# A change to a kernel

A Trainium2 kernel in raw Bass. Each change is traced through the code before it is run; then its result is given, and at the end why.

## The inputs

From the reference program:

~~~python
D_MODEL = 1024
BATCH = 1
SEQ = 1024
DEPTH = 1
D_MIX = D_MODEL
RET_WIDTH = D_MIX // 2
RET_HEADS = 4
RET_HEAD_DIM = RET_WIDTH // RET_HEADS
RET_CHUNK = 128
ROPE_BASE = 10000.0
SSM_WIDTH = D_MIX - RET_WIDTH
SSM_GROUP = 16
SSM_GROUPS = SSM_WIDTH // SSM_GROUP
SSM_STATE = 64
DT_MIN = 1e-3
DT_MAX = 1e-1
D_FF = 4 * D_MODEL
NORM_EPS = 1e-6
IN_COLS = 4 * RET_WIDTH + SSM_WIDTH
_first_inputs = first_inputs
CTX_LEN = 256
GRID_W = 64
D_SSM = D_MODEL
SSM_HEADDIM = 64
SSM_HEADS = D_SSM // SSM_HEADDIM
SSM_GROUPS_2 = 2
D_STATE = 128
D_CONV = 5
CHUNK = 128
D_POOL = D_MODEL
POOL_WINDOWS = (2, 4, 8, 16)
POOL_GROUP = D_POOL // len(POOL_WINDOWS)
D_MIX_2 = D_SSM + D_POOL
D_XBC = D_SSM + 2 * SSM_GROUPS_2 * D_STATE
D_IN_PROJ = D_SSM + D_XBC + 2 * SSM_HEADS + D_POOL
D_FF_2 = 4 * D_MODEL
EPS = 1e-6
IN_SPLITS = (D_SSM, D_SSM + D_XBC, D_SSM + D_XBC + 2 * SSM_HEADS)
_first_inputs_2 = second_inputs
_narrow_inputs = second_inputs
_drawn_inputs = setup_inputs
def setup_inputs(seed=0):
    out = dict(first_inputs(seed))
    for name, value in second_inputs(seed + 1).items():
        if name != "x":
            out[name + "_2"] = value
    return out
def setup_inputs(seed=0):
    import zlib
    import numpy as np
    out = dict(_drawn_inputs(seed))
    spreads = {}
    factors = {}
    for name, (base, spread) in spreads.items():
        noise = np.random.default_rng([zlib.crc32(name.encode()), seed]).standard_normal(out[name].shape)
        drawn = base * np.exp(spread * noise) if base else spread * noise
        out[name] = __import__('jax').numpy.asarray(drawn.astype(out[name].dtype))
    for name, factor in factors.items():
        out[name] = (out[name] * factor).astype(out[name].dtype)
    return out
~~~

## The kernel

This version passes the check below. Parts that the changes do not touch are left out, as marked.

~~~python
import math
from contextlib import ExitStack
import numpy as np
import concourse.bass as bass
from concourse import mybir
# ... lines 6 to 11 stand in the diff
SEQ = 1024
KT = D_MODEL // P
NC = SEQ // P
HALF = 512
LINE = 64
# ... lines 17 to 22 left out
GROUP_CH = 16
STEP = P // GROUP_CH
# ... lines 25 to 27 left out
GT = GPT // 2
D_FF = 4096
HID = 4
# ... lines 31 to 33 left out
CTX = 256
CC = CTX // P
TOK2 = CTX + SEQ
SSM_HEADS = 16
HDIM = 64
NGRP = 2
HPG = SSM_HEADS // NGRP
XBC_TILES = 12
TAPS = 5
GRID_W = 64
ROWS = SEQ // GRID_W
WINDOWS = (2, 4, 8, 16)
EDGE = max(WINDOWS) // 2
# ... lines 47 to 71 left out
IDENT, CENTER, TRI_LE, TRI_GE, TRI_GT, TRI_LT = range(6)
# ... lines 73 to 76 left out
MLP_TILES = (MLP_STEPS + 2) * STEP_TILES
ADA_TILES = 48
XBC_END = P1_TILES + P2_TILES + MLP_TILES + XBC_TILES
# ... lines 80 to 85 left out
    def link(self, ins):
        self.n += 1
        ins.then_inc(self.sem, 1)
        self.eng.wait_ge(self.sem, self.base + self.n)
# ... lines 90 to 98 left out
def bc(ap, dim, n):
    ap = ap.unsqueeze(dim)
    shape = list(ap.shape)
    shape[dim] = n
    return ap.broadcast_to(shape)
class Kit:
    pass
def placed(nc, ctx, k, names=""):
    at = [k.low_at]
    def sb(name, shape, dt=F32, high=False):
        size = -(-4 * math.prod(shape[1:]) // LINE) * LINE
        if high or at[0] + size > k.low_at + LOW_BYTES:
            sb.at = nc.sbuf_base
            return ctx.enter_context(nc.sbuf_tensor(name + names, shape, dt))
        sb.at, at[0] = at[0], at[0] + size
        return nc.alloc_sbuf_tensor_at(name + names, shape, dt, offset=sb.at)
    return sb
def open_kit(nc, ctx, d):
    k = Kit()
    def sb(name, shape, dt=F32):
        return ctx.enter_context(nc.sbuf_tensor(name, shape, dt))
    def sem(name):
        return ctx.enter_context(nc.semaphore(name))
    k.wstream = d.wstream
    k.ps = ctx.enter_context(nc.psum_tensor("ps", [P, 8, HALF], F32))
    k.w_raw = sb("w_raw", [P, 2, KT * P])
    k.mats = sb("mats", [P, 6, P])
    k.vecs = sb("vecs", [P, VEC_COLS])
    k.zeros = sb("zeros", [P, 1])
    k.mean_col, k.head_col, k.eps = sb("mean_col", [P, 1]), sb("head_col", [P, 1]), sb("eps", [P, 1])
    k.fold_col = sb("fold_col", [P, 1])
    k.c_silu = sb("c_silu", [P, KT, 2])
    k.ada_w = sb("ada_w", [P, KT * P])
# ... lines 132 to 142 left out
    k.pair_free = [sem("pair_free0"), sem("pair_free1")]
# ... lines 144 to 172 left out
        ins = pe.matmul(o, w_lo, a_hi[:, c], start=False, stop=last)
    return ins
def tile_products(pe, k, s, hi, lo, outs, kts=KT, at=0, kt0=0, opens=True, closes=True):
    for kt in range(kts):
        c = slice(at + kt * P, at + (kt + 1) * P)
        ins = products(pe, k.w_hi[:, s, c], k.w_lo[:, s, c], hi[:, kt0 + kt, :], lo[:, kt0 + kt, :], outs,
                       opens and kt == 0, closes and kt == kts - 1)
# ... lines 180 to 182 left out
def gemm(pe, k, n, s, uses, hi, lo, outs=None):
    pe.wait_ge(k.w_split, n + 1)
    pe.wait_ge(k.pair_free[s], uses)
    tile_products(pe, k, s, hi, lo, outs or both_halves(k, s)).then_inc(k.tile_done, 1)
def phase1(nc, k, d):
    with ExitStack() as ctx:
        sb = placed(nc, ctx, k)
        def sem(name):
            return ctx.enter_context(nc.semaphore(name))
# ... lines 192 to 204 left out
        hs = sb("hs", [P, 2, GT, STEP, GROUP_CH])
# ... lines 206 to 238 left out
        X = [k.ps[:, 4:6, :], k.ps[:, 6:8, :]]
        Xf = [x.rearrange("p a b -> p (a b)") for x in X]
        pair = [k.ps[:, 2 * s:2 * s + 2, :].rearrange("p a b -> p (a b)") for s in range(2)]
# ... lines 242 to 248 left out
        def _(sp):
# ... lines 250 to 259 left out
            sp.dma_start(k.mats[:, :, :], d.mats.rearrange("m p c -> p m c")).then_inc(const_in, 16)
# ... lines 261 to 464 left out
        def _(act):
            def step_sizes(i):
                act.wait_ge(prm_in, 16 * (i + 1))
                act.activation(sm[:, 0, :], prm[:, PRM["ldt"][0]:PRM["ldt"][1]], ACT.Exp).then_inc(dt_ready, 1)
            def parameters_act(i):
                act.wait_ge(mag_ready, i + 1)
                act.activation(sm[:, 3, :], sm[:, 2, :], ACT.Exp).then_inc(exps_ready, 1)
                act.activation(sm[:, 4, :], sm[:, 2, :], ACT.Exp, scale=float(STEP)).then_inc(exps_ready, 1)
# ... lines 473 to 489 left out
            act.activation(yc[:, :], Xf[0], ACT.Copy).then_inc(x_parts, 1)
# ... lines 491 to 605 left out
        def _(dve):
            ch = Chain(dve, dve_chain)
            tt, ts, stt = dve.tensor_tensor, dve.tensor_scalar, dve.scalar_tensor_tensor
# ... lines 609 to 801 left out
            def weights(i):
# ... lines 803 to 882 left out
def signals(nc, ctx, stage, names):
    return {n: ctx.enter_context(nc.semaphore(f"{stage}_{n}")) for n in names.split()}
# ... lines 885 to 892 left out
    def __init__(self, nc, ctx, name, k, w, gain, following=None, loads=False):
# ... lines 894 to 971 left out
        w, cols = self.w, half_of(h)
# ... lines 973 to 979 left out
        w, cols = self.w, slice(h * HC, (h + 1) * HC)
# ... lines 981 to 985 left out
        k, w, cols = self.k, self.w, half_of(h)
# ... lines 987 to 998 left out
        w, bias, cols = self.w, self.following[1], half_of(h)
# ... lines 1000 to 1007 left out
        k, w, cols = self.k, self.w, half_of(h)
# ... lines 1009 to 1049 left out
        ins = tile_products(pe, k, q, hi, lo, [(k.ps[:, 2 * q + h, :], half_of(h))], kts=KT // 2, at=part * (KT // 2) * P,
                            kt0=kt0, opens=part == 0, closes=part == 1)
# ... lines 1052 to 1134 left out
def phase2(nc, ctx, k, d, w, turn):
# ... lines 1136 to 1139 left out
    X, Xf = aux(k)
    pair = [k.ps[:, 2 * q:2 * q + 2, :].rearrange("p a b -> p (a b)") for q in range(2)]
# ... lines 1142 to 1182 left out
    def scalar(act):
        def high(t):
            act.activation(w.a_hi[:, t, :], ret[t][:, :], ACT.Copy).then_inc(s["mhi"], 1)
# ... lines 1186 to 1190 left out
        def out(i):
            q = i % 2
            act.wait_ge(k.pair_free[q], base // 2 + i // 2 + 1)
            act.activation(w.g_hi[:, i, :], w.mix[:, q, :], ACT.Copy).then_inc(s["yhi"], 1)
# ... lines 1195 to 1201 left out
        act.activation(yc[:, :], Xf[1], ACT.Copy).then_inc(s["centred"], 1)
# ... lines 1203 to 1212 left out
        def take(m, h):
            n, q = out0 + h * KT + m, m % 2
            act.wait_ge(k.tile_done, n + 1)
            act.activation(w.mix[:, m, half_of(h)], k.ps[:, 2 * q + h, :], ACT.Copy).then_inc(k.pair_free[q], 1)
# ... lines 1217 to 1219 left out
    def vector(dve):
        tt = dve.tensor_tensor
# ... lines 1222 to 1224 left out
        def glu(i):
# ... lines 1226 to 1230 left out
            tt(w.mix[:, q, :], pair[q], w.acc[:, :], ALU.mult).then_inc(k.pair_free[q], 1)
# ... lines 1232 to 1259 left out
        ch.link(dve.scalar_tensor_tensor(out=k.mod[:, m, :], in0=k.md[:, first:first + KT, who], scalar=1.0,
                                         in1=k.vecs[:, slice(*VEC[norm])], op0=ALU.add, op1=ALU.mult))
# ... lines 1262 to 1265 left out
def mlp_phase(nc, ctx, k, d, w, base, name, before, turn, ada=False, out=None, ahead=False):
# ... lines 1267 to 1269 left out
    if ada:
        ada_rows = w.place("ada_rows", [P, 3, P])
        ada_sum = w.place("ada_sum", [P, HID, 3, P])
        ada_w = [k.ada_w, w.place("ada_w", [P, KT * P])]
    xs = [ctx.enter_context(nc.semaphore(f"{name}_aux_free{q}")) for q in range(2)]
    rows_done, ada_done = (ctx.enter_context(nc.semaphore(f"{name}_{n}")) for n in ("ada_rows_done", "ada_done"))
    X, Xf = aux(k)
    pair = [k.ps[:, 2 * q:2 * q + 2, :].rearrange("p a b -> p (a b)") for q in range(2)]
# ... lines 1278 to 1309 left out
    def tensor(pe):
# ... lines 1311 to 1336 left out
        def half_step(first, h, other):
            n0, g0 = tile_base(first, h), hidden_uses(first, h)
            cols = half_of(h)
            for t in range(HID):
                n, q = n0 + t, t % 2
                outs = [(k.ps[:, 2 * q + h, :], cols)]
# ... lines 1343 to 1406 left out
    def scalar(act):
# ... lines 1408 to 1410 left out
        def rows_summed(i):
            act.wait_ge(rows_done, i)
            act.activation(ada_rows[:, :, :].rearrange("p m c -> p (m c)"), X[0][:, 0, 0:3 * P], ACT.Copy,
                           scale=float(D_MODEL)).then_inc(xs[0], 1)
# ... lines 1415 to 1427 left out
        def half_step(first, h, other, own):
# ... lines 1429 to 1438 left out
            def high(t):
                act.wait_ge(s["square"], g0 + t + 1)
                act.activation(w.g_hi[:, t, cols], w.tmp[:, t % 2, cols], ACT.Copy).then_inc(s["hhi"], 1)
# ... lines 1442 to 1492 left out
        def step(i, sums):
            n = BODY + i * per
            for t in range(HID):
                act.wait_ge(k.tile_done, n + t + 1)
                act.wait_ge(s["hlo"], i * HID + (2 * HID + max(t - 1, 0)))
                act.activation(w.tmp[:, t % 2, :], pair[t % 2], ACT.Relu).then_inc(k.pair_free[t % 2], 1)
                if sums:
                    modulations_summed(i, t)
                act.wait_ge(s["square"], i * HID + (2 * HID + t + 1))
                act.activation(w.g_hi[:, t, :], w.tmp[:, t % 2, :], ACT.Copy).then_inc(s["hhi"], 1)
# ... lines 1503 to 1521 left out
    def vector(dve):
        ch = Chain(dve, s["chain"])
        tt = dve.tensor_tensor
        def half_step(first, h, other, own):
# ... lines 1526 to 1528 left out
            def square(t):
                dve.wait_ge(k.pair_free[t % 2], (n0 + t) // 2 + 1)
                tmp = w.tmp[:, t % 2, cols]
                tt(tmp, tmp, tmp, ALU.mult).then_inc(s["square"], 1)
# ... lines 1533 to 1592 left out
        def weighted(i, t, who, at, first_sum):
            done = at * KT if at < HID else HID * KT + (at - HID) * 2 * KT
            dve.wait_ge(ada_in[at % 2], i * (ROUND_TILES // 2 * 16) + (at // 2 + 1) * 16)
            for kt in range(KT):
                for c in range(who):
                    sums, weights = ada_sum[:, t, first_sum + c, :], ada_w[at % 2][:, kt * P:(kt + 1) * P]
# ... lines 1599 to 1605 left out
        def step(i, sums):
            n = BODY + i * per
            for t in range(HID):
                dve.wait_ge(k.pair_free[t % 2], BODY // 2 + i * (per // 2) + t // 2 + 1)
                tt(w.tmp[:, t % 2, :], w.tmp[:, t % 2, :], w.tmp[:, t % 2, :], ALU.mult).then_inc(s["square"], 1)
# ... lines 1611 to 1617 left out
            for t in range(HID):
# ... lines 1619 to 1622 left out
                tt(w.mix[:, 2 * t, :], w.mix[:, 2 * t, :], pair[q], ALU.add).then_inc(k.pair_free[q], 1)
# ... lines 1624 to 1638 left out
ALL_C = NC + CC
XS0 = 4
PAD = TAPS // 2
RAW_X, RAW_C = 0, SEQ + 2 * PAD
RAW_COLS = TOK2 + 4 * PAD
# ... lines 1644 to 1646 left out
SC_FORE, SC_REAR, SC_HEAD, SC_T, SC_S = 0, P, 2 * P, 2 * P + 16, 2 * P + 17
SCAN_COLS = 2 * P + 19
# ... lines 1649 to 1651 left out
    pass
def open_scan(nc, ctx, k):
    v = Scan()
    v.place = sb = placed(nc, ctx, k)
    v.a_hi, v.a_lo = k.a_hi, k.a_lo
# ... lines 1657 to 1667 stand in the diff
        def sb(n, shape, dt=F32):
            return ctx.enter_context(nc.sbuf_tensor(n, shape, dt))
        regions = [k.ps[:, 3 * q:3 * q + 3, :].rearrange("p a b -> p (a b)") for q in range(2)]
        c_hi, c_lo = sb("hc_hi", [P, KT, CTX], F32R), sb("hc_lo", [P, KT, CTX], F32R)
        raw = sb("raw4", [P, RAW_COLS])
        dt, dta = sb("dt", [P, ALL_C, 32]), sb("dta", [P, ALL_C, 32])
        sums = sb("sums4", [P, NC, 2, 2, 2, SSM_HEADS], F32R)
        cv = sb("cv4", [P, 2, CONV_COLS])
        wdt_raw = k.ada_w[:, 0:KT * 32]
        WDT = KT * 32
        wdt_hi, wdt_lo = sb("wdt_hi", [P, WDT + 96], F32R), sb("wdt_lo", [P, WDT + 96], F32R)
# ... lines 1679 to 1684 stand in the diff
        acc = raw[:, 0:CTX]
# ... lines 1686 to 1692 stand in the diff
        t_done, t_free = [s["t_done0"], s["t_done1"]], [s["t_free0"], s["t_free1"]]
        ident = k.mats[:, IDENT, :]
        block = ctx.enter_context(nc.Block())
        @block.sync
        def _(sp):
            sp.dma_start(cx, d.ctxT).then_inc(s["x_in"], 16)
            sp.dma_start(v.rows[:, :], d.head_rows).then_inc(s["const"], 16)
            sp.dma_start(v.consts[:, :], d.scan_consts).then_inc(s["scan_in"], 16)
            sp.dma_start(wdt_raw, d.w_dt.rearrange("p t h -> p (t h)")).then_inc(s["const"], 16)
            stream_load(sp, k, B0 + 4, XBC_END + 4)
        @block.gpsimd
        def _(pool):
            stream_split(pool, k, B0 + 2, XBC_END + 2)
        @block.tensor
        def _(pe):
            def token_part(n, q, uses, halves=(0, 1)):
# ... lines 1709 to 1711 left out
                outs = [(regions[q][:, h * HALF:(h + 1) * HALF], slice(h * HALF, (h + 1) * HALF)) for h in halves]
# ... lines 1713 to 1766 left out
            token_part(n + XS0, 0, n // 2 + XS0 // 2)
            pe.wait_ge(s["dta_ready"], 1)
            pe.matmul(k.ps[:, 6, 0:160], k.mats[:, TRI_LE, :], dta[:, :, 0:16], start=True, stop=True)
            pe.matmul(k.ps[:, 6, 160:320], k.mats[:, TRI_GE, :], dta[:, :, 16:32], start=True, stop=True)\
              .then_inc(s["acs_mm"], 1)
            pe.matmul(k.ps[:, 7, 0:320], k.mean_col[:, 0:1].broadcast_to([P, P]), dta[:, :, :].rearrange("p c h -> p (c h)"),
                      start=True, stop=True).then_inc(s["tot_mm"], 1)
            context_part(0).then_inc(k.tile_done, 1)
            pe.wait_ge(s["evac_ready"], 3)
            for q in range(2):
                pe.wait_ge(s["silu"], 2 * (q + 1))
                transposes(0, q, v.bc[:, q, :], False)
            def value_transposes(j):
                for q in range(2):
# ... lines 1781 to 1786 stand in the diff
                tile(n + XS0 + 3 + 2 * j, 1, n // 2 + XS0 // 2 + 1 + j)
            gemm(pe, k, XBC_END, 0, XBC_END // 2, v.a_hi, v.a_lo)
            pe.wait_ge(s["sums_ready"], 1)
            pe.wait_ge(k.pair_free[1], XBC_END // 2)
            for c in range(NC):
                ins = pe.transpose(regions[1][:, c * P:(c + 1) * P],
                                   sums[:, c, :, :, :, :].bitcast(F32).rearrange("p d a b h -> p (d a b h)"), ident)
            ins.then_inc(s["sums_rows"], 1)
            value_transposes(PAIRS - 1)
        @block.scalar
        def _(act):
# ... lines 1798 to 1800 left out
            act.activation(wdt_hi[:, 0:WDT], wdt_raw, ACT.Copy).then_inc(s["wdt_hi"], 1)
# ... lines 1802 to 1807 left out
            def raw_out(n, q, j2, context=True):
                x0, split = RAW_X + PAD, SEQ if context else SEQ // 2
                act.wait_ge(k.tile_done, n + 1)
                act.wait_ge(s["conv"], j2)
                act.activation(raw[:, x0:x0 + split], regions[q][:, 0:split], ACT.Copy).then_inc(s["raw_ready"], 1)
                act.wait_ge(s["raw_ready"], j2 + 1)
# ... lines 1814 to 1819 left out
            def silu_out(j2, q, x_out, c_out):
                act.wait_ge(s["conv"], j2 + 1)
                act.activation(x_out, cv[:, q, 0:SEQ], ACT.Silu).then_inc(s["silu"], 1)
                act.activation(c_out, cv[:, q, CV_C:CV_C + CTX], ACT.Silu).then_inc(s["silu"], 1)
            def token_rows(j, q, cols):
                for m, (c0, c1) in enumerate(((0, 4), (4, 8), (8, 10))):
                    b = (3 * q + m) % 2
                    act.wait_ge(t_done[b], 3 * j + (3 * q + m) // 2 + 1)
                    act.activation(v.tok[:, c0:c1, cols], k.ps[:, 6 + b, 0:(c1 - c0) * P]
                                   .rearrange("p (c n) -> p c n", n=P), ACT.Copy).then_inc(t_free[b], 1)
            act.wait_ge(s["padded"], 1)
            def first_silu(i):
                silu_out(i, i % 2, v.bc[:, i, 0:SEQ], v.bc[:, i, SEQ:TOK2])
            def output_silu(i):
                half = SEQ // 2
                act.wait_ge(s["conv"], i + 1)
                for h in range(2):
                    act.activation(v.bc[:, i, h * half:(h + 1) * half], cv[:, i % 2, h * half:(h + 1) * half], ACT.Silu)\
                       .then_inc(s["silu"], 1)
# ... lines 1839 to 1845 left out
            act.activation(dt_rows[:, SEQ:TOK2], dt_ctx, ACT.Copy).then_inc(s["dt_rows"], 1)
            first_silu(1)
            act.wait_ge(s["dt_abs"], 1)
            act.activation(spl[:, 1, :], spl[:, 1, :], ACT.Exp).then_inc(s["dt_exp"], 1)
            act.activation(v.rows[:, 32:64], v.rows[:, 32:64], ACT.Exp).then_inc(s["a_exp"], 1)
            raw_out(B0 + 2, 0, 2, False)
            act.wait_ge(s["dt_done"], 1)
            act.activation(v.e_acs[:, :, :], v.acs[:, :, :], ACT.Exp).then_inc(s["evac_ready"], 1)
            act.activation(v.w_st[:, :, :], v.w_st[:, :, :], ACT.Exp).then_inc(s["evac_ready"], 1)
            act.activation(v.e_tot[:, :, :].rearrange("p c h -> p (c h)"), k.ps[:, 7, 0:320], ACT.Exp, scale=1.0 * D_MODEL)\
               .then_inc(s["evac_ready"], 1)
# ... lines 1857 to 1874 left out
            act.activation(inv_dt, log_dt, ACT.Exp, scale=-1.0).then_inc(s["log_out"], 1)
# ... lines 1876 to 1880 left out
        def _(dve):
            ch = Chain(dve, s["chain"])
            tt, ts, stt = dve.tensor_tensor, dve.tensor_scalar, dve.scalar_tensor_tensor
# ... lines 1884 to 1890 left out
            tt(wdt_lo[:, 0:WDT], wdt_raw, wdt_hi[:, 0:WDT].bitcast(F32), ALU.subtract).then_inc(s["wdt_ready"], 1)
# ... lines 1892 to 1908 left out
            dve.memset(raw[:, :], 0.0).then_inc(s["padded"], 1)
            def steps():
# ... lines 1911 to 1916 left out
                stt(out=e, in0=x, scalar=-1.0, in1=x, op0=ALU.mult, op1=ALU.min).then_inc(s["dt_abs"], 1)
# ... lines 1918 to 1932 left out
                tt(dta[:, :, :], dt[:, :, :], bc(v.rows[:, 32:64], 1, ALL_C), ALU.mult).then_inc(s["chain"], 1)
                ch.n += 1
                dve.wait_ge(s["chain"], ch.n)
                ts(dta[:, :, :], dta[:, :, :], -1.0, None, ALU.mult).then_inc(s["dta_ready"], 1)
            def convolve(i, q, tap, bias, evacuated, cols=CONV_COLS):
                out = cv[:, q, 0:cols]
                dve.wait_ge(s["raw_ready"], i + 1)
# ... lines 1940 to 1945 left out
                ins.then_inc(s["conv"], 1)
            w0, b0 = VEC["conv_w"][0], VEC["conv_b"][0]
            def first_tiles(i):
                if i >= 2:
                    dve.wait_ge(s["silu"], 2 * (i - 1))
                convolve(i, i % 2, lambda m: k.vecs[:, w0 + TAPS * i + m:w0 + TAPS * i + m + 1],
                         k.vecs[:, b0 + i:b0 + i + 1], B0 // 2 + i // 2 + 1, CONV_COLS if i < NGRP else SEQ)
            dve.wait_ge(s["padded"], 1)
# ... lines 1954 to 1961 left out
            stt(out=v.w_st[:, :, :], in0=k.ps[:, 7, 0:320].rearrange("p (c h) -> p c h", h=32), scalar=1.0 * D_MODEL,
                in1=v.acs[:, :, :], op0=ALU.mult, op1=ALU.subtract).then_inc(s["dt_done"], 1)
            first_tiles(2)
            dve.wait_ge(s["evac_ready"], 2)
# ... lines 1966 to 1971 stand in the diff
                    i = XS0 + 2 * j + q
                    dve.wait_ge(s["silu"], 2 * (i - 1))
                    dve.wait_ge(t_done[q], 3 * j + 2 + q)
                    convolve(i, q, lambda m, i=i: k.vecs[:, bass.ds(i * TAPS + (w0 + m), 1)],
                             k.vecs[:, bass.ds(i + b0, 1)], B0 // 2 + XS0 // 2 + 1 + j)
# ... lines 1977 to 1983 left out
            ch.mark(split_sums(0, by_direction(v.acs[:, 0:NC, :])))
            dve.wait_ge(s["log_out"], 2)
            ch.link(tt(inv_dt, inv_dt, dt[:, 0:NC, :], ALU.mult))
            ch.link(stt(out=log_dt, in0=inv_dt, scalar=-1.0, in1=log_dt, op0=ALU.add, op1=ALU.add))
# ... lines 1988 to 2000 stand in the diff
        def sb(n, shape, dt=F32):
            return ctx.enter_context(nc.sbuf_tensor(n, shape, dt))
        def over(n, tile):
            return nc.alloc_sbuf_tensor_at(n, [P, SEQ], F32, offset=k.a_at + tile * SEQ * 4)
        state, y_even, xw = (sb(n, [P, SEQ]) for n in ("state5", "y5", "xw5"))
        big = sb("big5", [P, 4, SEQ])
        pad = sb("pad5", [P, ROWS * (GRID_W + 2 * EDGE)])
        spare = v.tok[:, NC:ALL_C, :].rearrange("p a b -> p (a b)")
        state_f = v.bc[:, :, SEQ:TOK2]
        u_pad = big[:, 0:2, :].rearrange("p a (r c) -> p (a r) c", c=GRID_W)
        u_mid = u_pad[:, EDGE:EDGE + ROWS, :]
        back_tmp = big[:, 2, :]
        area = big[:, 3, :].rearrange("p (r c) -> p r c", r=ROWS)
        sums_r = spare[:, 0:(ROWS + 2 * EDGE) * GRID_W].rearrange("p (r c) -> p r c", c=GRID_W)
        sums_c = spare[:, 0:ROWS * (GRID_W + 2 * EDGE)].rearrange("p (r c) -> p r c", r=ROWS)
        c_pad = pad[:, :].rearrange("p (r c) -> p r c", r=ROWS)
        pooled = c_pad[:, :, EDGE:EDGE + GRID_W]
# ... lines 2018 to 2028 stand in the diff
        y_in, y_out = [s["y_in0"], s["y_in1"]], [s["y_out0"], s["y_out1"]]
        X, Xf = aux(k)
# ... lines 2031 to 2038 stand in the diff
        def heads(ap):
            return ap.rearrange("p (h n) -> p h n", h=SSM_HEADS)
        def values(c):
            return heads(v.tok[:, c, VAL:VAL + D_MODEL])
        def per_head(buf, c, r, n=HDIM):
            return bc(buf[:, c, SSM_HEADS * r:SSM_HEADS * (r + 1)], 2, n)
        @block.sync
        def _(sp):
            stream_load(sp, k, XBC_END + 4, UZ_END + 4)
# ... lines 2048 to 2061 left out
        def _(pool):
            pool.memset(big[:, 0:2, :], 0.0).then_inc(s["cleared"], 1)
            pool.memset(pad[:, :], 0.0).then_inc(s["cleared"], 1)
            stream_split(pool, k, XBC_END + 2, UZ_END + 2)
        @block.tensor
        def _(pe):
# ... lines 2068 to 2072 left out
            def ctx_states(first, cs):
                for m, c in enumerate(cs):
                    pe.wait_ge(s["xw_ready"], first + m + 1)
                    pe.wait_ge(x_free[m], first // 2)
                    add_state(X[m], c, ctx_values[first + m])
            def off(q, c):
                for g in range(NGRP):
                    ins = pe.matmul(X[q][:, g, :], v.bc[:, NGRP + g, c * P:(c + 1) * P], state[:, g * HALF:(g + 1) * HALF],
# ... lines 2081 to 2084 left out
            for i in range(NC):
# ... lines 2086 to 2088 left out
                off(0, c)
                pe.wait_ge(s["xw_ready"], back + i + 1)
                add_state(X[1], c)
                for q in range(0 if i else 1, 2):
                    n = XBC_END + 2 * i + q
# ... lines 2094 to 2127 stand in the diff
                for g in range(NGRP):
# ... lines 2129 to 2147 stand in the diff
            for i in range(NC):
# ... lines 2149 to 2155 stand in the diff
        @block.scalar
        def _(act):
            def load_area(g):
                act.dma_start(big[:, 3, :], d.pool_area[g, :, :]).then_inc(s["area_in"], 16)
            def rows_out(i, t):
                act.wait_ge(s["pooled"], i + 1)
# ... lines 2162 to 2168 stand in the diff
                ins.then_inc(s["moving_ready"], 1)
            load_area(KT // 2 - 1)
            act.wait_ge(s["cleared"], 2)
            for i in range(NC):
                c, t = NC - 1 - i, KT - 1 - i
                n = XBC_END + 2 * i
                act.wait_ge(s["y_ready"], i + 1)
                act.dma_start(d.y_tok[c, :, :], y_even[:, :]).then_inc(s["y_back"], 16)
                act.wait_ge(k.tile_done, n + 1)
                act.wait_ge(s["pooled"], i)
                act.activation(u_mid, pair[0].rearrange("p (r c) -> p r c", r=ROWS), ACT.Copy).then_inc(k.pair_free[0], 1)
# ... lines 2180 to 2183 left out
                act.activation(stage[:, :], pair[1], ACT.Silu).then_inc(k.pair_free[1], 1)
                act.wait_ge(k.pair_free[1], n // 2 + 1)
                act.dma_start(d.z_scr[i, :, :], stage[:, :]).then_inc(s["z_out"], 16)
                if i < NC - 1:
                    rows_out(i, t)
                if t % 2 == 0 and t:
                    load_area(t // 2 - 1)
# ... lines 2191 to 2211 stand in the diff
            for i in range(NC):
                if i + 1 < NC:
                    exps(i + 1)
                    copy_cb(i + 1)
                    if i + 2 < NC:
                        make_moving(i + 2)
                if i < SPLIT_EARLY:
                    act.wait_ge(s["d_in"], 16 * (i + 1))
                    act.activation(v.a_hi[:, i, :], stage[:, :], ACT.Copy).then_inc(s["dhi"], 1)
# ... lines 2221 to 2227 left out
        def _(dve):
            ch = Chain(dve, s["chain"])
            tt = dve.tensor_tensor
            def weigh(c, r, out=xw[:, :]):
                tt(heads(out), values(c), per_head(v.w_st, c, r), ALU.mult).then_inc(s["xw_ready"], 1)
# ... lines 2233 to 2244 left out
            def pool_tile(i):
# ... lines 2246 to 2248 left out
                dve.wait_ge(k.pair_free[0], XBC_END // 2 + i + 1)
# ... lines 2250 to 2258 left out
                doubling(u_pad, sums_r, lambda b, a, n: b[:, a:a + n, :] if b is not c_pad else pooled, ROWS, c_pad)
                doubling(c_pad, sums_c, lambda b, a, n: b[:, :, a:a + n], GRID_W, sums_c)
                dve.wait_ge(s["area_in"], 16 * (i // 2 + 1))
                ch.link(tt(pooled, sums_c[:, :, at:at + GRID_W], area, ALU.mult))
                tt(pooled, pooled, u_mid, ALU.subtract).then_inc(s["pooled"], 1)
            fore, rear = (NC, NC + 1), (ALL_C - 1, ALL_C - 2)
            for m, (c, r) in enumerate([(c, 0) for c in fore] + [(c, 1) for c in rear]):
# ... lines 2266 to 2268 left out
            from_ctx(0, fore, 0)
            ch.link(dve.tensor_copy(state_f, state[:, :].rearrange("p (a n) -> p a n", a=4)))
            from_ctx(1, rear, CC)
            weigh(NC - 1, 1)
# ... lines 2273 to 2279 stand in the diff
                tt(y_even[:, :], y_even[:, :], back_tmp, ALU.add).then_inc(s["y_ready"], 1)
                dve.wait_ge(s["x_done"], back + BWD_JOBS * i + 2)
                sum_state(c, 1, 1)
                if c:
                    weigh(c - 1, 1)
                pool_tile(i)
            dve.wait_ge(s["pooled"], KT)
# ... lines 2287 to 2296 stand in the diff
                tt(y_of[i % 2], y_of[i % 2], Xf[(i + 1) % 2], ALU.add).then_inc(s["y_ready"], 1)
# ... lines 2298 to 2324 stand in the diff
            last_sum(NC - 1)
def phase6(nc, ctx, k, d, w, turn):
    s = signals(nc, ctx, "p6", "d_in0 d_in1 d_in2 dhi dlo y_in z_in pool_out pmhi plo x_done x_free0 x_free1 sq added sums "
                               "root inv row raw hi lo")
    part = Engines()
    X, Xf = aux(k)
    pair = [k.ps[:, 2 * q:2 * q + 2, :].rearrange("p a b -> p (a b)") for q in range(2)]
    x_free = [s["x_free0"], s["x_free1"]]
    ident = k.mats[:, IDENT, :]
    PG = KT // NGRP
# ... lines 2335 to 2339 left out
    outs = [k.ps[:, 0:2, :], k.ps[:, 2:4, :], X[0], X[1]]
    DONE = 2
    flat = [o.rearrange("p a b -> p (a b)") for o in outs]
# ... lines 2343 to 2415 left out
    def scalar(act):
        def pooled_high(t):
            pool_products_done(act, t // 2 * 2 + 1)
            act.activation(w.a_hi[:, t, :], flat[t % FIRST], ACT.Copy, scale=vec("pool_scale", t)).then_inc(s["pmhi"], 1)
        for t in range(DONE):
            pooled_high(t)
        for j, t in enumerate(LATE):
            act.wait_ge(d_in[j], 16)
            act.activation(w.a_hi[:, t, :], late_buf[j], ACT.Copy).then_inc(s["dhi"], 1)
# ... lines 2425 to 2432 left out
        def pooled_part(m):
            q = m % 2
            act.wait_ge(k.tile_done, PM0 + m + 1)
            if m == PG - 1:
                act.wait_ge(s["sums"], NGRP)
            act.activation(w.mix[:, m, :], pair[q], ACT.Copy).then_inc(k.pair_free[q], 1)
# ... lines 2439 to 2442 left out
        def high(t):
            act.wait_ge(s["raw"], t + 1)
            act.activation(w.xr[:, t, :], w.tmp[:, t % 2, :], ACT.Copy).then_inc(s["hi"], 1)
# ... lines 2446 to 2462 left out
    def vector(dve):
        tt, stt = dve.tensor_tensor, dve.scalar_tensor_tensor
# ... lines 2465 to 2530 left out
    d.rope, d.head_consts, d.mats, d.pool_area = (arrays[n] for n in ("rope", "head_consts", "mats", "pool_area"))
    d.wstream, d.ada_w, d.w_dt = (arrays[n] for n in ("wstream", "ada_w", "w_dt"))
    d.xT, d.ctxT, d.vecs, d.prm = (arrays[n] for n in ("xT", "ctxT", "vecs", "prm"))
    d.d_rows, d.head_rows, d.scan_consts = arrays["d_rows"], arrays["head_rows"], arrays["scan_consts"]
# ... lines 2535 to 2565 left out
def tile_of(w, m, rows=slice(None)):
    w = w[rows, m * P:(m + 1) * P]
    return w.reshape(-1, P, P).transpose(1, 0, 2).reshape(P, -1)
def weight_stream(a):
# ... lines 2570 to 2577 left out
    def mlp(w1, w2):
        for b in (0, *range(MLP_STEPS), MLP_STEPS - 1):
            for m in range(HID):
                yield tile_of(w1, b * HID + m)
            rows = slice(b * HID * P, (b + 1) * HID * P)
# ... lines 2583 to 2598 left out
def shape_constants():
# ... lines 2600 to 2618 left out
    mats = np.zeros((6, P, P), f)
    mats[IDENT] = np.eye(P)
    mats[CENTER] = np.eye(P) - 1.0 / P
    mats[TRI_LE] = idx[:, None] <= idx[None, :]
    mats[TRI_GE] = idx[:, None] >= idx[None, :]
    mats[TRI_GT] = idx[:, None] > idx[None, :]
    mats[TRI_LT] = idx[:, None] < idx[None, :]
# ... lines 2626 to 2650 left out
    o["ada_w"] = np.stack([tile_of(a["w_ada_2"][0], m) for m in order + order[:2]])
# ... lines 2652 to 2688 left out
~~~

## The check

Each version is built for the chip and then run in the instruction-level simulator with its race detector on. The run must end, and the outputs must be finite and agree with the reference within bounds. A version can fail by a data race, a semaphore race, a deadlock, NaN or inf, wrong values, a read of memory that it has not written, or a refusal by the build. The simulator fills memory that was never written with NaN and refuses most reads of bytes that still belong to an earlier tile. The race detector takes semaphore waits and drains, with what follows from them, as order. Queue order serves between TensorE's matmuls and transposes, except in the row-tile case below; on another engine it does not order a compute instruction's write after an earlier compute instruction's read, whatever the distance. It also counts as data races, when nothing orders them, two engines on one PSUM bank and 32-partition quadrant, reads included; two matmuls from different row tiles of one tiling mode into one bank and quadrant; and two Pool instructions in which different Q7 cores both read or both write the same 16 partitions, the cores being counted from each operand's start partition. A wait on an engine's compute instruction covers its earlier compute instructions. Most reads of SBUF or PSUM bytes last written under another tensor's name are refused, padding included.

## Change 1, to the kernel above

~~~diff
--- before.py
+++ after.py
@@ -6,6 +6,7 @@
 from concourse.alu_op_type import AluOpType as ALU
 F32 = mybir.dt.float32
 F32R = mybir.dt.float32r
+I32 = mybir.dt.int32
 ACT = mybir.ActivationFunctionType
 P = 128
 D_MODEL = 1024
@@ -1657,11 +1658,12 @@
     v.tok = sb("tok", [P, ALL_C, (XBC_TILES - 2) * P])
     v.bc = sb("bcT", [P, 4, TOK2])
     v.l_rows, v.x_rows = sb("l_rows", [P, SEQ], F32R), sb("x_rows", [P, SEQ])
-    v.consts, v.square = sb("scan_consts", [P, SCAN_COLS]), sb("scan_square", [P, 3, P], F32R)
+    v.consts = sb("scan_consts", [P, SCAN_COLS])
     v.acs = k.ada_w[:, KT * 32:KT * 32 + ALL_C * 32].rearrange("p (c h) -> p c h", h=32)
     v.e_acs = sb("e_acs", [P, ALL_C, 32])
     v.e_tot, v.w_st = sb("e_tot", [P, ALL_C, 32]), sb("w_st", [P, ALL_C, 32])
     v.rows = sb("head_rows", [P, 80])
+    v.own = sb("own_weight", [P, NC, SSM_HEADS])
     return v
 def phase4(nc, k, d, v):
     with ExitStack() as ctx:
@@ -1679,6 +1681,8 @@
         col, rcol = sb("col4", [P, CC]), sb("rcol4", [P, CC])
         spl = v.bc[:, 2, 0:3 * ALL_C * 32].rearrange("p (j n) -> p j n", j=3)
         dt_rows = v.bc[0:32, 3, :]
+        own_bc = [v.tok[:, 0:NC, (XBC_TILES - 3 - g) * P:(XBC_TILES - 2 - g) * P] for g in range(NGRP)]
+        own_sums = regions[1][:, TOK2:TOK2 + NGRP * NC]
         dt_ctx = regions[0][0:32, TOK2:TOK2 + CTX]
         cx = v.tok[:, 0:KT, 0:CTX]
         ctx_sq = cv[:, :, :].rearrange("p a n -> p (a n)")[:, 0:KT * CTX].rearrange("p (t n) -> p t n", t=KT)
@@ -1686,7 +1690,7 @@
         log_dt, inv_dt = (v.bc[:, g, SEQ:TOK2].rearrange("p (c h) -> p c h", h=32) for g in (2, 3))
         s = signals(nc, ctx, "p4", "log_in log_out sums_ready sums_rows scan_in const x_in chain sq added sums root inv row hraw hhi hlo wdt_hi wdt_tail wdt_ready "
                                    "dt_raw dt_copied dt_rows dt_abs dt_exp dta_ready acs_mm tot_mm dt_done a_exp e_ready "
-                                   "evac_ready raw_ready conv silu padded t_done0 t_done1 t_free0 t_free1")
+                                   "own_in own_out evac_ready raw_ready conv silu padded t_done0 t_done1 t_free0 t_free1")
         B0 = P1_TILES + P2_TILES + MLP_TILES
         row, ctx_sums = regions[1][:, TOK2:TOK2 + CTX], regions[0][:, TOK2:TOK2 + CC]
         PAIRS = (XBC_TILES - XS0) // 2
@@ -1781,6 +1785,12 @@
                     pe.wait_ge(s["silu"], 2 * (XS0 + 2 * j + q + 1))
                     transposes(j + 1, q, cv[:, q, :], True)
             tile(n + XS0 + 1, 1, n // 2 + XS0 // 2)
+            pe.wait_ge(s["own_in"], NGRP)
+            for g in range(NGRP):
+                for c in range(NC):
+                    ins = pe.matmul(own_sums[:, g * NC + c:g * NC + c + 1], own_bc[g][:, c, :], k.mean_col[:, :],
+                                    start=True, stop=True)
+            ins.then_inc(s["own_out"], 1)
             with pe.Fori(0, PAIRS - 1) as j:
                 tile(n + XS0 + 2 + 2 * j, 0, n // 2 + XS0 // 2 + 1 + j)
                 value_transposes(j)
@@ -1966,6 +1976,10 @@
             tt(v.w_st[:, :, :], v.w_st[:, :, :], dt[:, :, :], ALU.mult).then_inc(s["e_ready"], 1)
             ts(inv_dt, dt[:, 0:NC, :], TINY, None, ALU.max).then_inc(s["log_in"], 1)
             first_tiles(3)
+            dve.wait_ge(s["silu"], 2 * XS0)
+            for g in range(NGRP):
+                tt(own_bc[g], v.bc[:, g, 0:SEQ].rearrange("p (c t) -> p c t", t=P),
+                   v.bc[:, NGRP + g, 0:SEQ].rearrange("p (c t) -> p c t", t=P), ALU.mult).then_inc(s["own_in"], 1)
             with dve.Fori(0, PAIRS) as j:
                 ch.enter(j, 2 * (TAPS - 1))
                 for q in range(2):
@@ -1988,13 +2002,18 @@
             ch.link(tt(log_dt, v.acs[:, 0:NC, :], log_dt, ALU.subtract))
             split_sums(1, by_direction(log_dt)).then_inc(s["sums_ready"], 1)
             dve.wait_ge(s["scan_in"], 16)
-            dve.tensor_copy(v.square[:, 0, :], k.mats[:, IDENT, :]).then_inc(s["chain"], 1)
-            dve.tensor_copy(v.square[:, 1:3, :], v.consts[:, 0:2 * P].rearrange("p (r t) -> p r t", r=2)).then_inc(s["chain"], 1)
+            dve.wait_ge(s["own_out"], 1)
+            for g in range(NGRP):
+                hs = slice(g * HPG, (g + 1) * HPG)
+                rear = slice(SSM_HEADS + g * HPG, SSM_HEADS + (g + 1) * HPG)
+                ch.link(tt(v.own[:, :, hs], dt[:, 0:NC, rear], bc(own_sums[:, g * NC:(g + 1) * NC], 2, HPG), ALU.mult))
+            ch.link(stt(out=v.own[:, :, :], in0=v.own[:, :, :], scalar=1.0 * D_MODEL,
+                        in1=bc(v.rows[:, 64:64 + SSM_HEADS], 1, NC), op0=ALU.mult, op1=ALU.add))
             dve.wait_ge(s["sums_rows"], 1)
             kind = [v.consts[:, SC_T + m:SC_T + m + 1] for m in range(3)]
             ts(v.x_rows[:, :], regions[1][:, 0:SEQ], kind[0], kind[1], ALU.mult, ALU.add).then_inc(s["chain"], 1)
             ts(v.l_rows[:, :], regions[1][:, 0:SEQ], kind[2], kind[0], ALU.mult, ALU.add).then_inc(s["chain"], 1)
-            ch.n += 4
+            ch.n += 2
             dve.wait_ge(s["chain"], ch.base + ch.n)
 def phase5(nc, k, d, v):
     with ExitStack() as ctx:
@@ -2018,11 +2037,10 @@
         fore_tmp, cb = pad[:, 0:SEQ], pad[:, SEQ:SEQ + NGRP * P].rearrange("p (g t) -> p g t", g=NGRP)
         y_odd = over("y_odd5", KT - 3)[:, :]
         moving = sb("moving5", [P, SSM_HEADS, P], F32R)
-        weights = [spare[:, 0:SEQ], spare[:, SEQ:2 * SEQ]]
         y_of = [y_even[:, :], y_odd]
         ctx_values = [xw, y_even, big[:, 2, :], xw]
         stage = k.ada_w
-        s = signals(nc, ctx, "p5", "chain xw_ready moving_ready d_done e_ready e_sum w_ready cb_done cb_ready off_done fore_ready fore_added "
+        s = signals(nc, ctx, "p5", "chain xw_ready moving_ready d_done chosen e_ready w_ready cb_done cb_ready off_done fore_ready fore_added "
                                    "st_done state_ready diag_done y_ready y_back y_out0 y_out1 y_in0 y_in1 z_out d_out "
                                    "d_in dhi dlo x_done x_free0 x_free1 cleared area_in pooled")
         x_free = [s["x_free0"], s["x_free1"]]
@@ -2031,8 +2049,7 @@
         pair = [k.ps[:, 2 * q:2 * q + 2, :].rearrange("p a b -> p (a b)") for q in range(2)]
         VAL = NGRP * P
         BWD_JOBS = 2
-        EXPS = 2 * NGRP
-        ident_r, masks = v.square[:, 0, :], [v.square[:, 1 + r, :] for r in range(2)]
+        after = v.consts[:, SC_FORE:SC_FORE + P].bitcast(I32)
         back = 2 * CC
         fwd = back + BWD_JOBS * NC
         block = ctx.enter_context(nc.Block())
@@ -2094,34 +2111,40 @@
                     gemm(pe, k, n, q, n // 2, v.a_hi, v.a_lo)
             def here(i):
                 return slice(i * P, (i + 1) * P)
-            def exponents(i):
+            def exponents(i, g):
                 pe.wait_ge(s["moving_ready"], i + 1)
-                for j in range(EXPS):
-                    g, r, use = j // 2, j % 2, EXPS * i + j
-                    if use >= 2:
-                        pe.wait_ge(s["e_ready"], use - 1)
-                    if i and j == 0:
-                        pe.wait_ge(s["cb_ready"], i)
-                    rows = slice(r * P // 2, (r + 1) * P // 2)
-                    outs = [k.ps[:, 2 * r + b, :].rearrange("p (h t) -> p h t", t=P) for b in range(2)]
-                    for out in outs:
-                        pe.matmul(out, ident_r, bc(masks[r], 1, HPG // 2), start=True, stop=False)
-                    for b, out in enumerate(outs):
-                        at = g * HPG + b * HPG // 2
-                        ins = pe.matmul(out, v.l_rows[rows, here(i)], moving[rows, at:at + HPG // 2, :], start=False, stop=True)
-                    ins.then_inc(s["d_done"], 1)
+                if i or g:
+                    pe.wait_ge(s["e_ready"], NGRP * i + g)
+                if i and g == 0:
+                    pe.wait_ge(s["cb_ready"], i)
+                for b in range(2):
+                    at = g * HPG + b * HPG // 2
+                    for r in range(2):
+                        rows = slice(r * P // 2, (r + 1) * P // 2)
+                        ins = pe.matmul(k.ps[:, 2 * r + b, :].rearrange("p (h t) -> p h t", t=P), v.l_rows[rows, here(i)],
+                                        moving[rows, at:at + HPG // 2, :], start=True, stop=True)
+                ins.then_inc(s["d_done"], 1)
             def products_cb(i):
-                pe.wait_ge(s["e_ready"], EXPS * i + 3)
+                pe.wait_ge(s["chosen"], NGRP * (i + 1))
                 for g in range(NGRP):
-                    ins = pe.matmul(k.ps[:, 0, g * P:(g + 1) * P], v.bc[:, g, here(i)], v.bc[:, NGRP + g, here(i)],
+                    ins = pe.matmul(k.ps[:, 2, g * P:(g + 1) * P], v.bc[:, g, here(i)], v.bc[:, NGRP + g, here(i)],
                                     start=True, stop=True)
                 ins.then_inc(s["cb_done"], 1)
+            def own_chunk(i, g):
+                pe.wait_ge(s["w_ready"], NGRP * i + g + 1)
+                for h in range(g * HPG, (g + 1) * HPG):
+                    cols = slice(h % HPG * P, (h % HPG + 1) * P)
+                    ins = pe.matmul(Xf[(i + 1) % 2][:, h * HDIM:(h + 1) * HDIM], big[:, i % 2 * NGRP + g, cols],
+                                    v.tok[:, i, VAL + h * HDIM:VAL + (h + 1) * HDIM], start=True, stop=True)
+                return ins
             def forward(i):
                 y_at, st_at = (i + 1) % 2, i % 2
                 pe.wait_ge(s["state_ready"], i + 1)
                 for g in range(NGRP):
                     ins = pe.matmul(X[y_at][:, g, :], v.bc[:, NGRP + g, here(i)], state[:, half_of(g)], start=True, stop=True)
                 ins.then_inc(s["off_done"], 1)
+                if i + 1 < NC:
+                    exponents(i + 1, 0)
                 pe.wait_ge(s["xw_ready"], back + NC + i + 1)
                 if i:
                     pe.wait_ge(s["y_ready"], NC + i)
@@ -2129,19 +2152,16 @@
                     ins = pe.matmul(X[st_at][:, g, :], v.tok[:, i, g * P:(g + 1) * P], xw[:, half_of(g)], start=True, stop=True)
                 ins.then_inc(s["st_done"], 1)
                 if i + 1 < NC:
-                    exponents(i + 1)
+                    exponents(i + 1, 1)
+                pe.wait_ge(s["fore_ready"], i + 1)
+                own_chunk(i, 0)
+                if i + 1 < NC:
                     products_cb(i + 1)
-                pe.wait_ge(s["fore_ready"], i + 1)
-                for h in range(SSM_HEADS):
-                    g, cols = h // HPG, slice(h % HPG * P, (h % HPG + 1) * P)
-                    if h % HPG == 0:
-                        pe.wait_ge(s["w_ready"], 2 * i + g + 1)
-                    ins = pe.matmul(Xf[y_at][:, h * HDIM:(h + 1) * HDIM], weights[g][:, cols],
-                                    v.tok[:, i, VAL + h * HDIM:VAL + (h + 1) * HDIM], start=True, stop=True)
-                ins.then_inc(s["diag_done"], 1)
+                own_chunk(i, 1).then_inc(s["diag_done"], 1)
             for q in range(2):
                 pe.wait_ge(k.pair_free[q], UZ_END // 2)
-            exponents(0)
+            for g in range(NGRP):
+                exponents(0, g)
             products_cb(0)
             for q in range(2):
                 pe.wait_ge(x_free[q], fwd // 2)
@@ -2149,7 +2169,7 @@
                 forward(i)
             pe.wait_ge(k.w_split, UZ_END + 1)
             pe.wait_ge(s["dlo"], 2)
-            pe.wait_ge(s["e_ready"], EXPS * NC)
+            pe.wait_ge(s["e_ready"], NGRP * NC)
             for e in range(2):
                 tile_products(pe, k, UZ_END % 2, v.a_hi, v.a_lo, [(k.ps[:, 2 * e + h, :], half_of(h)) for h in range(2)],
                               kts=2, at=e * 2 * P)
@@ -2162,7 +2182,7 @@
                 act.dma_start(d.u_scr[t, :, :].rearrange("p (r c) -> p r c", r=ROWS), pooled).then_inc(s["d_out"], 16)
             def make_moving(i):
                 if i:
-                    act.wait_ge(s["d_done"], EXPS * i)
+                    act.wait_ge(s["d_done"], NGRP * i)
                 for h in range(SSM_HEADS):
                     ins = act.activation(moving[:, h, :], v.x_rows[:, i * P:(i + 1) * P], ACT.Copy,
                                          scale=v.consts[:, SC_HEAD + h:SC_HEAD + h + 1])
@@ -2191,21 +2211,20 @@
                 if i == 0:
                     make_moving(0)
             def exps(i):
-                for j in range(EXPS):
-                    g, r = j // 2, j % 2
-                    act.wait_ge(s["d_done"], EXPS * i + j + 1)
-                    if i:
-                        act.wait_ge(s["w_ready"], 2 * (i - 1) + g + 1)
-                    else:
-                        act.wait_ge(s["pooled"], KT)
-                    act.activation(big[:, j, :], pair[r], ACT.Exp).then_inc(s["e_ready"], 1)
+                if i >= 2:
+                    act.wait_ge(s["diag_done"], i - 1)
+                else:
+                    act.wait_ge(s["pooled"], KT)
+                for g in range(NGRP):
+                    act.wait_ge(s["chosen"], NGRP * i + g + 1)
+                    act.activation(big[:, i % 2 * NGRP + g, :], pair[0], ACT.Exp).then_inc(s["e_ready"], 1)
             def copy_cb(i):
                 act.wait_ge(s["cb_done"], i + 1)
                 if i:
                     act.wait_ge(s["w_ready"], 2 * i)
                 else:
                     act.wait_ge(s["d_out"], 16 * KT)
-                act.activation(pad[:, SEQ:SEQ + NGRP * P], k.ps[:, 0, 0:NGRP * P], ACT.Copy).then_inc(s["cb_ready"], 1)
+                act.activation(pad[:, SEQ:SEQ + NGRP * P], k.ps[:, 2, 0:NGRP * P], ACT.Copy).then_inc(s["cb_ready"], 1)
             exps(0)
             copy_cb(0)
             make_moving(1)
@@ -2273,7 +2292,7 @@
             for i in range(NC):
                 c = NC - 1 - i
                 dve.wait_ge(s["y_back"], 16 * i)
-                ch.link(tt(heads(y_even[:, :]), values(c), bc(v.rows[:, 64:64 + SSM_HEADS], 2, HDIM), ALU.mult))
+                ch.link(tt(heads(y_even[:, :]), values(c), bc(v.own[:, c, :], 2, HDIM), ALU.mult))
                 dve.wait_ge(s["x_done"], back + BWD_JOBS * i + 1)
                 tt(heads(back_tmp), heads(Xf[0]), per_head(v.e_acs, c, 1), ALU.mult).then_inc(x_free[0], 1)
                 dve.wait_ge(x_free[0], back // 2 + i + 1)
@@ -2287,10 +2306,10 @@
             dve.wait_ge(x_free[1], fwd // 2)
             dve.tensor_copy(state[:, :].rearrange("p (a n) -> p a n", a=4), state_f).then_inc(s["state_ready"], 1)
             weigh(0, 0)
-            def add_decays(i):
-                for g in range(NGRP):
-                    dve.wait_ge(s["e_ready"], EXPS * i + 2 * g + 2)
-                    tt(big[:, 2 * g, :], big[:, 2 * g, :], big[:, 2 * g + 1, :], ALU.add).then_inc(s["e_sum"], 1)
+            def choose(i, g):
+                dve.wait_ge(s["d_done"], NGRP * i + g + 1)
+                fore, rear = (p.rearrange("p (h t) -> p h t", h=HPG) for p in pair)
+                dve.copy_predicated(fore, bc(after, 1, HPG), rear).then_inc(s["chosen"], 1)
             def last_sum(i):
                 dve.wait_ge(s["diag_done"], i + 1)
                 dve.wait_ge(s["fore_added"], i + 1)
@@ -2298,27 +2317,33 @@
                 if i < SPLIT_EARLY:
                     dve.wait_ge(s["dhi"], i + 1)
                     tt(v.a_lo[:, i, :], stage[:, :], v.a_hi[:, i, :].bitcast(F32), ALU.subtract).then_inc(s["dlo"], 1)
+            for g in range(NGRP):
+                choose(0, g)
             for i in range(NC):
-                add_decays(i)
+                dve.wait_ge(s["cb_ready"], i + 1)
+                for g in range(NGRP):
+                    dve.wait_ge(s["e_ready"], NGRP * i + g + 1)
+                    decays = big[:, i % 2 * NGRP + g, :].rearrange("p (h t) -> p h t", h=HPG)
+                    tt(decays, decays, bc(cb[:, g, :], 1, HPG), ALU.mult).then_inc(s["w_ready"], 1)
                 if i:
                     last_sum(i - 1)
-                dve.wait_ge(s["cb_ready"], i + 1)
-                for g in range(NGRP):
-                    dve.wait_ge(s["e_sum"], 2 * i + g + 1)
-                    tt(weights[g].rearrange("p (h t) -> p h t", h=HPG), big[:, 2 * g, :].rearrange("p (h t) -> p h t", h=HPG),
-                       bc(cb[:, g, :], 1, HPG), ALU.mult).then_inc(s["w_ready"], 1)
                 dve.wait_ge(s["off_done"], i + 1)
                 if i:
                     dve.wait_ge(s["y_ready"], NC + i)
                 else:
                     dve.wait_ge(s["d_out"], 16 * KT)
                 tt(heads(fore_tmp), heads(Xf[(i + 1) % 2]), per_head(v.e_acs, i, 0), ALU.mult).then_inc(s["fore_ready"], 1)
+                if i + 1 < NC:
+                    choose(i + 1, 0)
                 dve.wait_ge(y_in[i % 2], 16 * (i // 2 + 1))
                 dve.wait_ge(s["fore_ready"], i + 1)
                 tt(y_of[i % 2], y_of[i % 2], fore_tmp, ALU.add).then_inc(s["fore_added"], 1)
-                dve.wait_ge(s["st_done"], i + 1)
+                dve.wait_ge(s["off_done"], i + 1)
                 dve.wait_ge(s["state_ready"], i + 1)
                 ch.link(tt(heads(state[:, :]), heads(state[:, :]), per_head(v.e_tot, i, 0), ALU.mult))
+                if i + 1 < NC:
+                    choose(i + 1, 1)
+                dve.wait_ge(s["st_done"], i + 1)
                 tt(state[:, :], state[:, :], Xf[i % 2], ALU.add).then_inc(s["state_ready"], 1)
                 if i + 1 < NC:
                     weigh(i + 1, 0)
~~~

### Trace

1. Hunks in order.
 - `I32` is added.
 - `open_scan`: `v.square` is removed, `v.own` [P, 8, 16] is added.
 - phase4: `own_bc` views `v.tok[:, 0:8, ...]`, tile columns 9 (g=0) and 8 (g=1); `own_sums` is `regions[1][:, 1280:1296]`; semaphores `own_in`, `own_out`.
 - PE: 16 one-column matmuls after `tile(n + XS0 + 1, 1, ...)`.
 - DVE: two products after `first_tiles(3)`; `v.own` is built late; `ch.n += 4` becomes 2.
 - phase5: `weights`, `e_sum` and the mask matmuls go; `chosen`, `copy_predicated` on PSUM, `after` as int32, and `big` double-buffered by `i % 2` come in; cb moves from bank 0 to bank 2.

2. Space. `v.square` was 3*128*4 = 1536 bytes; `v.own` is 8*16*4 = 512. Use falls. `NC * SSM_HEADS` tiles fit the same placement scheme.

3. Own-weight algebra. The diagonal of C·B per token is the sum over state of `v.bc[g]*v.bc[NGRP+g]`; a matmul with stationary [state, 128 tokens] and moving `mean_col` [P,1] gives token-partition sums over D_MODEL, and `scalar=1.0 * D_MODEL` undoes that, as `e_tot` does. The result is D + dt_rear·CB. The new choice takes one decay per (source, target), so the diagonal carries fore only and the rear diagonal goes to `v.own`. `values(c)` multiplies it. The sum is consistent if `after` is nonzero strictly where rear applies.

4. `after` comes from `v.consts[:, 0:128]`, `SC_FORE`. Formerly it was an additive mask for fore, large negative where fore is forbidden and 0 elsewhere. Bitcast to int32, a negative float is nonzero and 0.0 is zero, so the predicate is true exactly where fore is masked. Could the masked diagonal belong to neither? Fore includes its diagonal in the usual form and rear's moved to `own`; the host lines for `scan_consts` are left out, and no hunk changes them. -0.0 would be a nonzero pattern, but its presence is not shown.

5. `own_bc` memory. `v.tok` columns 8*128..10*128 in chunks 0..7. `cx = v.tok[:, 0:KT, 0:CTX]` covers columns 0..255, disjoint. `transposes(j+1, q, ..., True)` writes value columns: VAL = 256; j=0, q=0,1 takes columns 256..511; pair 3 (last) takes 1024..1279. That is tiles 8 and 9, so `own_bc` overlaps only the last pair's rows. The last `value_transposes(PAIRS-1)` on PE follows `own` matmuls by far, and ACT's `token_rows` waits on `t_done`, incremented after those matmuls on PE. The wait covers earlier PE instructions, so the overwrite is ordered.

6. `own_sums` in PSUM. `regions[1]` is banks 3..5; column 1280 is bank 5 offset 256. `row` used 1024..1279 of that region. Do `tile(...)` context outputs land in bank 5 columns 1024..1279? The tile at q=1 writes `regions[1]`, with context at 1024..1279. Matmul with start=True clears bits of bank 5: after the tile is complete, its groups are closed, so data remain. Within the next tile on q=1, start=True on columns 1024..1279 leaves 1280+ data intact. DVE reads `own_sums` after `own_out`.

7. Bank 5 concurrency. Tile XS0+1 in q=1 increments `tile_done`, then ACT reads region 1 banks 3..5 in `raw_out`, including context columns in bank 5. The PE own matmuls wait only on `own_in >= 2`, then write bank 5 columns 1280..1295, all quadrants. Is ACT's context read of tile XS0+1 ordered against them? `own_in` increments on DVE after `silu >= 2*XS0` = 8, meaning four silus pairs: tiles 0..3. ACT order: are raw_out of tiles 4 and 5 before or after the silus of 2 and 3? `own_in` is met from silus of i=0..3 only. `raw_out(n+5)` waits `tile_done`, which comes from the tile immediately before the own matmuls on PE, and `conv >= j2` = 5; conv 5 is made by the DVE Fori's first trip, which stands after the own products. So at tile 5's `tile_done`, ACT's raw_out for j2=5 waits conv >= 5, which happens after own products on DVE but not after the own matmuls on PE.

8. Question: can ACT read bank 5 while PE writes own sums? PE, after tile 5, has usually met `own_in` and issues 16 matmuls straight away. ACT for tile 5 reads `regions[q][:, 0:split]` with split 1024, banks 3 and 4 first, then the context copy from lines left out. The context flag reads 1024..1279 of bank 5. Its waits: `tile_done`, `conv`, `raw_ready`. None names `own_out`, and nothing printed does except DVE. A wait on `tile_done` covers PE work up to the tile, not the later own matmuls. The conv wait derives from DVE, which does not wait on `own_out` until after its Fori.9. Does another order close it? PE reaches the own matmuls after `own_in` = 2. ACT reaches tile 5's copy after conv 5. Conv 5's DVE trip (j=0, q=0) waits `t_done[0] >= 2`, already supplied by `transposes(0, ...)`, which precede tile 5 on PE. So the printed waits give both streams the same release point and no edge between them. Step 6's layout needs a correction: TOK2 = 1280, so `row` is 1280..1535 and context is 1024..1279; both stay in bank 5. The ACT loop body and the context copy are left out; an ACT order putting tile 5's copy behind a `t_done` from `value_transposes(0)` could hide it, but no printed line shows one. The Trainium skill's PSUM page says two engines on one bank and quadrant collide even at disjoint columns.

10. The late DVE read of `own_sums`. It follows the last convolution, which waits on the last evacuation, and PE's `sums` transposes touch banks 3 and 4 only. `own_out` is awaited. `ch.n += 2` matches two unlinked increments, `x_rows` and `l_rows`.

11. phase5 PSUM. `choose` reads banks 2, 3 and writes 0, 1 after `d_done`; exponents of the next g wait `e_ready`, which follows `chosen`. `copy_predicated` takes one PSUM data input with an SBUF mask. cb in bank 2 waits `chosen` = 2(i+1), and `exponents(i+1, 0)` waits `cb_ready`. These accesses are ordered.

12. phase5 buffers and progress. For i=0, `exps` takes `big` slots 0, 1 after `pooled`; i=1 takes 2, 3; i=2 waits `diag_done` 1. In `forward(0)`, `exponents(1,1)` needs `e_ready` 3, which needs `chosen` 3, issued by DVE just after `fore_ready` 1; `products_cb(1)` needs `chosen` 4, which needs only `off_done` and `d_done` 4. At i=7 the guards drop out. No cycle appears.

13. Weighing. The phase5 rewrite holds together. The fault met first is phase4: the own-weight matmuls write bank 5 while tile XS0+1's context columns in that bank await evacuation, with no printed wait between. The forecast is a data race by bank conflict, with the unprinted ACT loop order as the residual doubt.

Verdict before the run: it fails with a data race (chance of passing: 33 in 100).

### Result

The version failed with a data race.

~~~text
PsumBankConflict: PSUM bank conflict (core 0): Activation READ(ps) and the earlier PE WRITE(ps) both use PSUM bank 5, partitions 0-31, and nothing orders them: the earlier instruction is PE instruction #5895 and engine Activation is only synchronized with PE instructions through #5879.
Prior Instruction I-9101 :  PE Matmult out=[dt.float32@ps_set+2831:[[4096, 128], [1, 1]]] in=[dt.float32@mean_col_set:[[1, 128], [1, 1]], dt.float32@tok_8511_set+9984:[[12800, 128], [1, 128]]] start_tensor_calc=True stop_tensor_calc=True tile_size=(128, 128) tile_position=(0, 0)  update:S[p4_own_out]++1
Current Instruction I-9489 : ACT Activation wait:S[p4_raw_ready]>=6 out=[dt.float32@raw4_set+1030:[[1288, 128], [1, 256]]] in=[dt.float32@ps_set+2560:[[4096, 128], [1, 256]], 0, 1, 0] func=ActivationFunctionType.Copy  update:S[pair_free1]++1
~~~

## Trying a fix

Step 8 found this. PE #5895, the last own-weight matmul, writes bank 5, while the Activation copy waiting `raw_ready` >= 6 is synchronized only through #5879, 16 matmuls earlier. The own matmuls must precede tile `XS0 + 1`, so that its `tile_done` covers them.

~~~diff
--- before.py
+++ after.py
@@ -1785,5 +1785,4 @@
                     pe.wait_ge(s["silu"], 2 * (XS0 + 2 * j + q + 1))
                     transposes(j + 1, q, cv[:, q, :], True)
-            tile(n + XS0 + 1, 1, n // 2 + XS0 // 2)
             pe.wait_ge(s["own_in"], NGRP)
             for g in range(NGRP):
@@ -1792,4 +1791,5 @@
                                     start=True, stop=True)
             ins.then_inc(s["own_out"], 1)
+            tile(n + XS0 + 1, 1, n // 2 + XS0 // 2)
             with pe.Fori(0, PAIRS - 1) as j:
                 tile(n + XS0 + 2 + 2 * j, 0, n // 2 + XS0 // 2 + 1 + j)
~~~

`own_in` follows `silu` 8 and the fourth convolution, so tile 3 has left bank 5 before the own matmuls. Tile 5's `tile_done` then covers them, and its outputs end at column 1279, below `own_sums`. No printed step toward `own_in` needs tile 5, so a deadlock is unlikely. The remaining doubt is phase5, which the first fault hid: the `after` mask values and the predicated copy on PSUM. Chance of passing: 80 in 100.

The patched version passed the check.

The pass confirms that the own matmuls no longer conflict with the tile's evacuation; it was not run on a chip. The patch cures the fault and keeps the whole change; it also orders tile `XS0 + 1` after `own_in`. The cause's "must precede" is too strong: `dve.wait_ge(s["own_out"], 1)` before DVE's Fori would also order that copy, through `conv`. Whether tile 3 used bank 5 at all is not printed: its convolution covers only `SEQ` columns, which end in bank 4. That bank 5 was free before the own matmuls therefore rests partly on left-out lines and on the pass.

## Why change 1 failed

The deciding rule is bank × quadrant exclusion, different columns included, reads as well as writes. The check applies it, and the Trainium skill's PSUM page states it. Before the change, PE's next writes to region 1 after this tile came with the next q=1 tile, which is given a `pair_free` count to wait for.

A chip would be harmed if the two overlap in time: the same page measures an error and wrong data for colliding reads.

The trace in hindsight. Steps 7 to 9 decided it, with the right pair, bank and missing edge.

Step 6, "`row` used 1024..1279": `row` is 1280..1535 of the region, as step 9 corrects.

Step 9, "the same release point": PE is released by `own_in` 2, and ACT's copy only by `conv` 5, which DVE reaches later. The missing edge stands all the same, since neither wait orders the copy after the own matmuls.

Step 12, "`chosen` 4, which needs only `off_done` and `d_done` 4": on DVE, `choose(1, 1)` also stands behind `y_in[0]` >= 16, `fore_ready` 1 and `state_ready` 1.

The first result settles the doubt over ACT's left-out loop and context copy: no hidden `t_done` wait covers the pair. The patched version leaves the phase5 lines alone and passes, which bears out steps 11 and 12 on order and progress, and shows that step 4's mask values, set on left-out host lines, give outputs within bounds.

To carry over. When matmuls are slipped in behind a tile, list every bank and quadrant that the tile still holds for evacuation. A write to even unused columns of one of them needs an order against the evacuating read, in either direction: the matmuls wait for the evacuation, or the evacuation waits, directly or through another engine, for the matmuls. A place ahead of the tile whose completion it awaits gives the second.
